# A change to a kernel

A Trainium2 kernel in Tile. Each change is traced through the code before it is run; then its result is given, and at the end why.

## The inputs

From the reference program:

~~~python
D_MODEL = 1024
BATCH = 1
SEQ = 256
DEPTH = 2
GRID_W = 64
EPS = 1e-6
NA_HEADS = 8
NA_HEAD_DIM = 64
NA_WIN_R = 8
NA_WIN_C = 16
NA_QCOLS = 16
NA_KCOLS = 2 * NA_WIN_C
GLA_HEADS = 4
GLA_DK = 64
GLA_DV = 128
GLA_GATE_RANK = 16
GLA_GATE_TAU = 16.0
GLA_CHUNK = 64
MLA_HEADS = 4
MLA_Q_RANK = 256
MLA_KV_RANK = 256
MLA_NOPE = 128
MLA_ROPE = 64
MLA_V = 128
MLA_QBLOCK = 128
ROPE_THETA = 10000.0
D_FF = 2816
N_BRANCH = 3
NA_W = NA_HEADS * NA_HEAD_DIM
GLA_QK_W = GLA_HEADS * GLA_DK
GLA_V_W = GLA_HEADS * GLA_DV
MLA_QK_HEAD = MLA_NOPE + MLA_ROPE
MLA_V_W = MLA_HEADS * MLA_V
IN_SPLITS = (NA_W, NA_W, NA_W,
             GLA_QK_W, GLA_QK_W, GLA_V_W, GLA_V_W, GLA_GATE_RANK, GLA_GATE_RANK,
             MLA_Q_RANK, MLA_KV_RANK, MLA_ROPE,
             N_BRANCH * D_MODEL)
D_IN = 6752
kernel_name = "hybrid_na_gla_mla_macaron_encoder"
~~~

The reference program's inputs, by name, type and shape:

~~~text
x: float32 [1, 256, 1024]
ffn1_norm: float32 [2, 1024]
ffn1_w1: float32 [2, 1024, 2816]
ffn1_w3: float32 [2, 1024, 2816]
ffn1_w2: float32 [2, 2816, 1024]
mix_norm: float32 [2, 1024]
w_in: float32 [2, 1024, 6752]
na_q_norm: float32 [2, 64]
na_k_norm: float32 [2, 64]
na_rpb: float32 [2, 8, 15, 31]
gla_gf_up: float32 [2, 16, 256]
gla_gf_bias: float32 [2, 256]
gla_gb_up: float32 [2, 16, 256]
gla_gb_bias: float32 [2, 256]
gla_out_norm: float32 [2, 128]
mla_cq_norm: float32 [2, 256]
mla_ckv_norm: float32 [2, 256]
mla_w_uq: float32 [2, 256, 768]
mla_w_ukv: float32 [2, 256, 1024]
mla_q_norm: float32 [2, 192]
mla_k_norm: float32 [2, 192]
w_br_na: float32 [2, 512, 1024]
w_br_gla: float32 [2, 512, 1024]
w_br_mla: float32 [2, 512, 1024]
w_out: float32 [2, 1024, 1024]
ffn2_norm: float32 [2, 1024]
ffn2_w1: float32 [2, 1024, 2816]
ffn2_w3: float32 [2, 1024, 2816]
ffn2_w2: float32 [2, 2816, 1024]
~~~

## The kernel

This version passes the check below. Parts that the changes do not touch are left out, as marked.

~~~python
import numpy as np
import concourse.bass as bass
import concourse.tile as tile
from concourse import mybir
F32 = mybir.dt.float32
F32R = mybir.dt.float32r
BF = mybir.dt.bfloat16
I32 = mybir.dt.int32
AF = mybir.ActivationFunctionType
ALU = mybir.AluOpType
AX = mybir.AxisListType
DEPTH = 2
D = 1024
SEQ = 256
DFF = 2816
NCH = DFF // 256
NB = DFF // 128
EPS = 1e-6
GATE0 = 416
GATEN = 408
SPLIT_AHEAD = 2
RAW_BUFS = 3
HL_BUFS = 4
S2_BUFS = 31
FIRST_R = 2
ROW = {}
# ... lines 27 to 30 left out
ROWN = _o
COL = {"naq": 0, "nak": 1, "gf": 2, "gb": 4}
COLN = 6
class Task:
    def __init__(self, gen, wait):
        self.gen, self.wait, self.done = gen, wait, False
def body(tc, T):
# ... lines 38 to 40 left out
    with ctx:
        ctx.enter_context(tc.manual_schedule())
        cst = ctx.enter_context(tc.tile_pool(name="cst", bufs=1))
        wp = ctx.enter_context(tc.tile_pool(name="wp", bufs=1))
        sp = ctx.enter_context(tc.tile_pool(name="sp", bufs=1))
        sm = ctx.enter_context(tc.tile_pool(name="sm", bufs=1))
        pp = ctx.enter_context(tc.tile_pool(name="pp", bufs=1, space=bass.MemoryType.PSUM))
        PE, ACT, DVE, POOL = nc.tensor, nc.scalar, nc.vector, nc.gpsimd
        def s2(shape=(128, 512), dt=F32):
            return sp.tile(list(shape), dt, name="s2", tag="s2", bufs=S2_BUFS)
        def small(n, dt=F32, tag="sm", bufs=24):
            return sm.tile([128, n], dt, name=tag, tag=tag, bufs=bufs)
        def bank(tag, bufs):
            return pp.tile([128, 512], F32, name=tag, tag=tag, bufs=bufs)
        acc_t = lambda: bank("acc", 4)
        tr_t = lambda: bank("ta", 4)
        at_t = lambda: bank("ta", 4)
        units = []
        for l in range(DEPTH):
            W = T["layers"][l]
            for c in range(NB):
                units.append((W["f1_w13"][c], 2048))
            for u in range(NCH):
                units.append((W["f1_w2"][u], 2048))
            def add(nm):
                for kh in range(2):
                    units.append((W["in_" + nm][kh], 2048))
            add("m")
            add("gr")
            add("r")
            units.append((W["uq"], 1536))
            add("nv")
            add("nq")
            units.append((W["ukv"], 2048))
            add("gv")
            add("nk")
            for j in range(2):
                units.append((W["in_qk"][j], 2048))
# ... lines 79 to 93 left out
        NU = len(units)
        raws, hls = {}, {}
        st = {"dma": 0, "hi": 0, "lo": 0, "next": 0}
        def dma_to(i):
            while st["dma"] <= min(i, NU - 1):
                j = st["dma"]
                ap, F = units[j]
                r = wp.tile([128, 2048], F32, name="raw", tag="raw", bufs=RAW_BUFS)
                if j == 0:
                    for q in range(4):
                        nc.sync.dma_start(out=r[:, q * 512:q * 512 + 512], in_=ap[:, q * 512:q * 512 + 512])
                else:
                    nc.sync.dma_start(out=r[:, :F], in_=ap)
                raws[j] = r
                st["dma"] += 1
        def half(p):
            j, h = divmod(p, 2)
            F = units[j][1]
            return j, h, slice(h * F // 2, (h + 1) * F // 2)
        def emit_hi():
            j, h, sl = half(st["hi"])
            dma_to(j)
            if h == 0:
                hls[j] = wp.tile([128, 2, 2048], F32R, name="hl", tag="hl", bufs=HL_BUFS)
            ACT.activation(out=hls[j][:, 0, sl], in_=raws[j][:, sl], func=AF.Copy)
            st["hi"] += 1
        def emit_lo():
            j, h, sl = half(st["lo"])
            hl, r = hls[j], raws[j]
            DVE.tensor_tensor(out=hl[:, 1, sl], in0=r[:, sl], in1=hl[:, 0, sl].bitcast(F32), op=ALU.subtract)
            st["lo"] += 1
            if h == 1:
                del raws[j]
                dma_to(j + RAW_BUFS)
        def split_to(n):
            n = min(n, 2 * NU)
            while st["lo"] < n:
                if st["hi"] == st["lo"]:
                    emit_hi()
                emit_lo()
        def unit():
            i = st["next"]
            st["next"] += 1
            split_to(2 * i + 3)
            return hls[i]
        def fill():
            lim = 2 * min(st["next"] + SPLIT_AHEAD, NU)
            while st["lo"] < st["hi"]:
                emit_lo()
            for _ in range(2 if st["hi"] < lim - 1 else 1):
                if st["hi"] < lim:
                    emit_hi()
        tasks = []
        def step(tk):
            try:
                tk.wait = next(tk.gen) or 1
            except StopIteration:
                tk.done = True
                tasks.remove(tk)
        def tick(fill_last=False):
            if not fill_last:
                fill()
            for tk in list(tasks):
                if tk.done:
                    continue
                tk.wait -= 1
                if tk.wait <= 0:
                    step(tk)
            if fill_last:
                fill()
        def spawn(gen, wait=1):
            tk = Task(gen, wait)
            tasks.append(tk)
            return tk
        def finish(tk):
            while not tk.done:
                step(tk)
        x = cst.tile([128, 2, D], F32, name="x")
        idt = cst.tile([128, 128], F32, name="idt")
        xT = cst.tile([128, 2, 2, 8, 128], F32R, name="xT")
        gates = cst.tile([128, 2, 2048], F32, name="gates")
        rope = cst.tile([128, 2, 2, 64], F32, name="rope")
        am = cst.tile([128, 64], I32, name="am")
        aT = [cst.tile([128, 2, 2, 128], F32, name=f"aT{t}") for t in range(2)]
        gcol = cst.tile([128, 8], F32, name="gcol")
        mhalf = cst.tile([128, 16], F32, name="mhalf")
        ones = cst.tile([128, 1], F32, name="ones")
        zT = cst.tile([32, 2, 256], F32R, name="zT")
        def load_consts():
            nc.gpsimd.dma_start(out=rope, in_=T["rope"])
            nc.gpsimd.dma_start(out=am, in_=T["am"])
            for t in range(2):
                POOL.memset(aT[t], 0.0)
        def load_gain(ap):
            g = small(8, tag="gain", bufs=2)
            nc.gpsimd.dma_start(out=g, in_=ap)
            return g
        params = {}
        def load_params(l):
            W = T["layers"][l]
            row = sp.tile([128, ROWN], F32, name="row", tag="row", bufs=1)
            nc.gpsimd.dma_start(out=row, in_=W["row"].partition_broadcast(128))
            col = sp.tile([128, COLN], F32, name="col", tag="col", bufs=2)
            nc.gpsimd.dma_start(out=col, in_=W["col"])
            gup = sp.tile([32, 512], F32, name="gup", tag="gup", bufs=1)
            nc.gpsimd.dma_start(out=gup, in_=W["gup"])
            params[l] = (row, col, gup)
        def junk(n):
            return sp.tile([128, 512], BF, name="junk", tag="junk", bufs=1)[:, :n]
        def rsqrt(ss, n, count, t=None):
            if t is None:
                DVE.tensor_scalar(ss[:, :n], ss[:, :n], 1.0 / count, EPS, op0=ALU.mult, op1=ALU.add)
            else:
                DVE.tensor_scalar(ss[:, :n], ss[:, :n], rs_sq[t, count], EPS, op0=ALU.mult, op1=ALU.add)
            r = small(n)
            POOL.tensor_tensor(out=r[:, :n], in0=ss[:, :n], in1=mhalf[:, :n], op=ALU.pow)
            if t is not None:
                DVE.tensor_scalar(r[:, :n], r[:, :n], rs_x[t], None, op0=ALU.mult)
            return r
        def split_bank(ps, hi, lo, n=512):
            ACT.activation(out=hi, in_=ps, func=AF.Copy)
            DVE.tensor_tensor(out=lo, in0=ps, in1=hi.bitcast(F32), op=ALU.subtract)
        rs_x = {}
        rs_sq, rs_b, ss_x = {}, {}, {}
        def xdst(t, h):
            return [xT[:, t, w, 4 * h:4 * h + 4, :].rearrange("p k n -> p (k n)") for w in range(2)]
        def norm_task(t, h, G):
            sl = slice(h * 512, h * 512 + 512)
# ... lines 222 to 227 left out
            for k in range(4):
                kk = 4 * h + k
                ACT.activation(out=xT[:, t, 0, kk, :], in_=ps[:, k * 128:(k + 1) * 128], func=AF.Copy,
                               scale=G[:, kk:kk + 1])
            for k in range(4):
                kk = 4 * h + k
                DVE.scalar_tensor_tensor(out=xT[:, t, 1, kk, :], in0=ps[:, k * 128:(k + 1) * 128],
                                         scalar=G[:, kk:kk + 1], in1=xT[:, t, 0, kk, :].bitcast(F32),
                                         op0=ALU.mult, op1=ALU.subtract)
            ACT.activation(out=junk(512), in_=x[:, t, sl], func=AF.Square, accum_out=ss_x[t][:, h:h + 1])
# ... lines 238 to 240 left out
        def rs_task(t):
            ss = ss_x[t]
            DVE.tensor_tensor(out=ss[:, 0:1], in0=ss[:, 0:1], in1=ss[:, 1:2], op=ALU.add)
            r = rs_x[t] = small(1)
            DVE.tensor_scalar(ss[:, 1:2], ss[:, 0:1], 1.0 / D, EPS, op0=ALU.mult, op1=ALU.add)
            POOL.tensor_tensor(out=r, in0=ss[:, 1:2], in1=mhalf[:, 0:1], op=ALU.pow)
            yield 1
            for count in (64, 256):
                q = rs_sq[t, count] = small(1)
                DVE.tensor_scalar(q, r, r, 1.0 / count, op0=ALU.mult, op1=ALU.mult)
        def rs_ready():
            for t in range(2):
                finish(rs_tk[t])
        def rs_bcast():
            rs_ready()
            ps = tr_t()
            for t in range(2):
                PE.transpose(ps[:, t * 128:t * 128 + 128], rs_x[t].to_broadcast([128, 128]), idt)
            o = rs_b["x"] = sp.tile([128, 256], F32, name="rsb", tag="rsb", bufs=1)
            ACT.activation(out=o, in_=ps[:, :256], func=AF.Copy)
        def start_first():
            POOL.memset(mhalf, -0.5)
            POOL.memset(ones, 1.0)
            ACT.activation(out=junk(1), in_=ones, func=AF.Copy)
            nc.scalar.dma_start(out=gcol, in_=T["gcol"])
            nc.gpsimd.dma_start(out=idt, in_=T["ident"])
            xr = [s2((128, 2, 256)) for _ in range(4)]
            for j in range(2):
                raws[j] = wp.tile([128, 2048], F32, name="raw", tag="raw", bufs=RAW_BUFS)
            for q in range(4):
                sl = slice(q * 512, q * 512 + 512)
                nc.sync.dma_start(out=xr[q], in_=T["xT"][:, 2 * q:2 * q + 2, :])
                nc.sync.dma_start(out=raws[0][:, sl], in_=units[0][0][:, sl])
            for p in range(2):
# ... lines 275 to 277 left out
            hl = hls[0] = wp.tile([128, 2, 2048], F32R, name="hl", tag="hl", bufs=HL_BUFS)
# ... lines 279 to 282 left out
            def part(acc, hl, ks, b):
                o = acc[b][:, :256].rearrange("p (t n) -> p t n", t=2)
                for k in ks:
                    a = k * 256 + b * 128
                    mm(o, hl[:, 0, a:a + 128], xT[:, :, 0, k, :], k == 0, False)
                    mm(o, hl[:, 0, a:a + 128], xT[:, :, 1, k, :], False, False)
                    mm(o, hl[:, 1, a:a + 128], xT[:, :, 0, k, :], False, k == 7)
            accs = [[at_t(), at_t()], [acc_t(), acc_t()]]
            raw0 = raws[0]
            for q in range(4):
                sl = slice(q * 512, q * 512 + 512)
                ks = (2 * q, 2 * q + 1)
                for k in ks:
                    ACT.activation(out=xT[:, :, 0, k, :], in_=xr[q][:, k % 2, :].rearrange("p (t n) -> p t n", t=2),
                                   func=AF.Copy, scale=gcol[:, k:k + 1])
                ACT.activation(out=hl[:, 0, sl], in_=raw0[:, sl], func=AF.Copy)
                for k in ks:
                    DVE.scalar_tensor_tensor(out=xT[:, :, 1, k, :],
                                             in0=xr[q][:, k % 2, :].rearrange("p (t n) -> p t n", t=2),
                                             scalar=gcol[:, k:k + 1], in1=xT[:, :, 0, k, :].bitcast(F32),
                                             op0=ALU.mult, op1=ALU.subtract)
                DVE.tensor_tensor(out=hl[:, 1, sl], in0=raw0[:, sl], in1=hl[:, 0, sl].bitcast(F32), op=ALU.subtract)
                for b in range(2):
                    part(accs[0], hl, ks, b)
            st["next"] = 2
            for p in range(2):
                split_to(3 + p)
                for b in range(2):
                    part(accs[1], hls[1], range(4 * p, 4 * p + 4), b)
                if p == 0:
                    split_to(4)
            split_to(6)
            for t in range(2):
                ss_x[t] = small(2)
                for h in range(2):
                    ACT.activation(out=junk(512), in_=x[:, t, h * 512:h * 512 + 512], func=AF.Square,
                                   accum_out=ss_x[t][:, h:h + 1])
            for t in range(2):
                rs_tk[t] = run(rs_task(t))
                step(rs_tk[t])
            return accs
        def X(hl, k, t):
            return xT[:, t, hl, k, :]
        def mm(out, lhsT, rhs, start, stop):
            PE.matmul(out=out, lhsT=lhsT, rhs=rhs, start=start, stop=stop, skip_group_check=True)
        def burst(acc, lh, hl, ks, t, N, start, stop, k0=0):
            n = len(ks)
            for i, k in enumerate(ks):
                a, b = (i + k0) * N, (i + k0 + 1) * N
                mm(acc, lh(0, k, t), hl[:, 0, a:b], start and i == 0, False)
                mm(acc, lh(0, k, t), hl[:, 1, a:b], False, False)
                mm(acc, lh(1, k, t), hl[:, 0, a:b], False, stop and i == n - 1)
        def run(g):
            return spawn(g)
        def drain(f, t, acc):
            g = f(t, acc)
            if g is None:
                return None
            return run(g)
        def dense8(N, evac, pre=None, between=None):
            tks = []
            if pre is not None:
                ua, ub = unit(), unit()
                for t in range(2):
                    for h in range(2):
                        finish(pre[t, h])
                    acc = acc_t()
                    burst(acc[:, :N], X, ua, range(4), t, N, True, False)
                    tick(t == 0)
                    burst(acc[:, :N], X, ub, range(4, 8), t, N, False, True)
                    tks.append(drain(evac, t, acc))
                    tick()
                return tks
            accs = [acc_t(), acc_t()]
            for kh in range(2):
                u = unit()
                for t in range(2):
                    if kh == 0 and between:
                        between(t)
                    burst(accs[t][:, :N], X, u, range(4 * kh, 4 * kh + 4), t, N, kh == 0, kh == 1)
                    if kh:
                        tks.append(drain(evac, t, accs[t]))
                    tick()
            return tks
        def wide_out(first, lhs, nu, done):
            accs = {}
            hold = []
            for u in range(nu):
                hl = unit()
                if u >= nu - 2:
                    hold.append((u, hl))
                    continue
                for t in range(2):
                    if u == 0:
                        accs[t] = (acc_t(), acc_t())
                    wide_burst(accs[t], lhs, u, hl, t, u == 0, False)
                    tick()
            for t in range(2):
                for h in range(2):
                    for u, hl in hold:
                        for kk in range(2):
                            a = kk * 1024 + h * 512
                            mm(accs[t][h], lhs(0, u, kk, t), hl[:, 0, a:a + 512], False, False)
                            mm(accs[t][h], lhs(0, u, kk, t), hl[:, 1, a:a + 512], False, False)
                            mm(accs[t][h], lhs(1, u, kk, t), hl[:, 0, a:a + 512], False, u == nu - 1 and kk == 1)
                    done(t, h, accs[t][h])
                    tick(True)
        def wide_burst(acc, lhs, u, hl, t, start, stop):
            for kk in range(2):
                s, e = start and kk == 0, stop and kk == 1
                for w in range(2):
                    for h in range(2):
                        mm(acc[h], lhs(0, u, kk, t), hl[:, w, kk * 1024 + h * 512:kk * 1024 + h * 512 + 512],
                           s and w == 0, False)
                for h in range(2):
                    mm(acc[h], lhs(1, u, kk, t), hl[:, 0, kk * 1024 + h * 512:kk * 1024 + h * 512 + 512], False, e)
        def ffn(norms, after, prefetch, first=None, out=None):
            uT = {}
            def tform(i, hl, t):
                acc = acc_t()
                burst(acc[:, :256], X, hl, range(8), t, 256, True, True)
                s = s2((128, 128))
                if not rs_tk[t].done and t not in rs_x:
                    step(rs_tk[t])
                ACT.activation(out=s, in_=acc[:, :128], func=AF.Silu, scale=rs_x[t])
                DVE.scalar_tensor_tensor(out=s, in0=acc[:, 128:256], scalar=rs_x[t], in1=s,
                                         op0=ALU.mult, op1=ALU.mult)
                return s
            def tr_task(us):
                ps = tr_t().rearrange("p (k t n) -> p k t n", k=2, t=2)
                for t in range(2):
                    for i in range(2):
                        PE.transpose(ps[:, i, t, :], us[i, t], idt)
                for i in range(2):
                    o = uT[i] = s2((128, 2, 256), F32R)
                    split_bank(ps[:, i].rearrange("p t n -> p (t n)"), o[:, 0, :], o[:, 1, :])
                return
                yield
            def fdrain(i, a, b=None):
                g = s2((128, 2, 256))
                rb = rs_b["x"]
                if b is None:
                    DVE.tensor_tensor(out=g, in0=a, in1=rb[:, None, :].to_broadcast([128, 2, 256]), op=ALU.mult)
                else:
                    DVE.tensor_tensor(out=g[:, 0, :], in0=a, in1=rb, op=ALU.mult)
                    DVE.tensor_tensor(out=g[:, 1, :], in0=b, in1=rb, op=ALU.mult)
                ACT.activation(out=g[:, 0, :], in_=g[:, 0, :], func=AF.Silu)
                yield 1
                DVE.tensor_tensor(out=g[:, 0, :], in0=g[:, 0, :], in1=g[:, 1, :], op=ALU.mult)
                o = uT[i] = s2((128, 2, 256), F32R)
                ACT.activation(out=o[:, 0, :], in_=g[:, 0, :], func=AF.Copy)
                yield 1
                DVE.tensor_tensor(out=o[:, 1, :], in0=g[:, 0, :], in1=o[:, 0, :].bitcast(F32), op=ALU.subtract)
            def fform(i):
                hl = unit()
                acc = acc_t().rearrange("p (b n) -> p b n", b=2)
                for b in range(2):
                    o = acc[:, b, :].rearrange("p (t n) -> p t n", t=2)
                    for k in range(8):
                        a = k * 256 + b * 128
                        mm(o, hl[:, 0, a:a + 128], xT[:, :, 0, k, :], k == 0, False)
                        mm(o, hl[:, 0, a:a + 128], xT[:, :, 1, k, :], False, False)
                        mm(o, hl[:, 1, a:a + 128], xT[:, :, 0, k, :], False, k == 7)
                    if b == 0:
                        tick()
                if i == (FIRST_R if first is not None else 2):
                    rs_bcast()
                    if first is not None:
                        for j in range(2):
                            drains[j] = run(fdrain(j, first[j][0][:, :256], first[j][1][:, :256]))
                        for j, a in held:
                            drains[j] = run(fdrain(j, a))
                if "x" in rs_b:
                    drains[i] = run(fdrain(i, acc))
                else:
                    held.append((i, acc))
                tick()
            us, drains, held = {}, {}, []
            if first is None:
                h2 = [unit(), unit()]
                for t in range(2):
                    finish(norms[t, 0])
                    finish(norms[t, 1])
                    for i in range(2):
                        us[i, t] = tform(i, h2[i], t)
                        tick(t == 0)
                utr = spawn(tr_task(us), 2)
            for i in range(2, NB):
                fform(i)
                if i == 4:
                    prefetch()
                    if first is not None:
                        load_consts()
                    if first is None:
                        finish(utr)
            def lhs(hl, u, kk, t):
                if 2 * u + kk in drains:
                    finish(drains.pop(2 * u + kk))
                return uT[2 * u + kk][:, hl, t * 128:t * 128 + 128]
            def done(t, h, acc):
                w = 512 if out is None else 256
                for a in range(0, 512, w):
                    sl = slice(h * 512 + a, h * 512 + a + w)
                    DVE.scalar_tensor_tensor(out=x[:, t, sl], in0=acc[:, a:a + w], scalar=0.5, in1=x[:, t, sl],
                                             op0=ALU.mult, op1=ALU.add)
                    if out is not None:
                        nc.sync.dma_start(out=out[t * 128:(t + 1) * 128, sl], in_=x[:, t, sl])
                if out is None:
                    after(t, h)
            wide_out(True, lhs, NCH, done)
        def mixer(l, norms, after, prefetch):
            W = T["layers"][l]
            row, col, gup = params.pop(l)
            R = {k: row[:, a:b] for k, (a, b) in ROW.items()}
            gqk_na = small(1)
            DVE.scalar_tensor_tensor(out=gqk_na, in0=col[:, 0:1], scalar=0.125, in1=col[:, 1:2],
                                     op0=ALU.mult, op1=ALU.mult)
            sg, cn, rl, nqk, nav, gvt, ssr = {}, {}, {}, {}, {}, {}, {}
            def pow_(ss, n):
                r = small(n)
                POOL.tensor_tensor(out=r[:, :n], in0=ss[:, :n], in1=mhalf[:, :n], op=ALU.pow)
                return r
            def mean(ss, n, count, t=None):
                DVE.tensor_scalar(ss[:, :n], ss[:, :n], 1.0 / count if t is None else rs_sq[t, count], EPS,
                                  op0=ALU.mult, op1=ALU.add)
            def ev_gr(t, acc):
                s = sg[t] = s2()
                ACT.activation(out=s, in_=acc, func=AF.Silu, scale=rs_x[t])
                POOL.tensor_tensor(out=s.rearrange("p (h v) -> p h v", h=4),
                                   in0=s.rearrange("p (h v) -> p h v", h=4),
                                   in1=R["gn"][:, None, :].to_broadcast([128, 4, 128]), op=ALU.mult)
            def ev_m(t, acc):
                ss = small(2)
                for j in range(2):
                    ACT.activation(out=junk(256), in_=acc[:, j * 256:j * 256 + 256], func=AF.Square,
                                   accum_out=ss[:, j:j + 1])
                mean(ss, 2, 256, t)
                r = pow_(ss, 2)
                yield 1
                DVE.tensor_scalar(r, r, rs_x[t], None, op0=ALU.mult)
                c = cn[t] = s2()
                for j, nm in enumerate(("cq", "ckv")):
                    sl = slice(j * 256, j * 256 + 256)
                    DVE.scalar_tensor_tensor(out=c[:, sl], in0=acc[:, sl], scalar=r[:, j:j + 1], in1=R[nm],
                                             op0=ALU.mult, op1=ALU.mult)
            cT = {}
            def c_task(deps):
                for d in deps:
                    finish(d)
                yield 1
                for j in range(2):
                    ps = tr_t().rearrange("p (k t n) -> p k t n", k=2, t=2)
                    for t in range(2):
                        for k in range(2):
                            PE.transpose(ps[:, k, t, :], cn[t][:, j * 256 + k * 128:j * 256 + k * 128 + 128], idt)
                    hi, lo = s2(dt=F32R), s2(dt=F32R)
                    split_bank(ps.rearrange("p k t n -> p (k t n)"), hi, lo)
                    cT[j] = (hi, lo)
                    yield 1
            def ev_r(t, acc):
                r = rl[t] = small(96, tag="rl", bufs=2)
                DVE.tensor_scalar(r, acc[:, :96], rs_x[t], None, op0=ALU.mult)
                ACT.activation(out=gates[:, t, :GATE0], in_=acc[:, 96:512], func=AF.Copy, scale=rs_x[t])
                ssr[t] = small(1)
                ACT.activation(out=junk(64), in_=r[:, :64], func=AF.Square, accum_out=ssr[t])
            def ev_g(g):
                def f(t, acc):
                    a = GATE0 + g * GATEN
                    ACT.activation(out=gates[:, t, a:a + GATEN], in_=acc[:, :GATEN], func=AF.Copy, scale=rs_x[t])
                return f
            def ev_nqk(nm):
                def f(t, acc):
                    sq = s2()
                    ACT.activation(out=sq, in_=acc, func=AF.Square)
                    ss = small(8)
                    DVE.tensor_reduce(out=ss, in_=sq.rearrange("p (h d) -> p h d", h=8), axis=AX.X, op=ALU.add)
                    mean(ss, 8, 64, t)
                    r = pow_(ss, 8)
                    yield 1
                    DVE.tensor_scalar(r, r, rs_x[t], None, op0=ALU.mult)
                    o = nqk[nm, t] = s2()
                    DVE.tensor_tensor(out=o.rearrange("p (h d) -> p h d", h=8),
                                      in0=acc.rearrange("p (h d) -> p h d", h=8),
                                      in1=r[:, :, None].to_broadcast([128, 8, 64]), op=ALU.mult)
                return f
            def ev_copy(dst):
                def f(t, acc):
                    dst[t] = s2()
                    ACT.activation(out=dst[t], in_=acc, func=AF.Copy, scale=rs_x[t])
                return f
            def ev_v(t, acc):
                v = s2()
                ACT.activation(out=v, in_=acc, func=AF.Copy, scale=rs_x[t])
                yield 3
                for j in range(4):
                    if t == 0:
                        nav[j] = s2()
                    k0 = min(max(16 * j - 8, 0), 32)
                    for r in range(2):
                        nc.sync.dma_start(out=nav[j][64 * t + 32 * r:64 * t + 32 * r + 32, :],
                                            in_=v[64 * r + k0:64 * r + k0 + 32, :])
            yT = {}
            def normalise(P, sums):
                rs = small(2)
                DVE.reciprocal(rs, sums)
                for t in range(2):
                    (POOL if t else DVE).tensor_scalar(P[:, t, :], P[:, t, :], rs[:, t:t + 1], None, op0=ALU.mult)
            def p_trans(P):
                ps = tr_t().rearrange("p (b t n) -> p b t n", b=2, t=2)
                for t in range(2):
                    for b in range(2):
                        PE.transpose(ps[:, b, t, :], P[:, t, b * 128:b * 128 + 128], idt)
                hi, lo = s2((128, 2, 256), F32R), s2((128, 2, 256), F32R)
                split_bank(ps.rearrange("p b t n -> p b (t n)"), hi, lo)
                return hi, lo
            def ysplit(ps, key, j):
                hi, lo = s2(dt=F32R), s2(dt=F32R)
                split_bank(ps, hi, lo)
                yT[key, j] = (hi, lo)
            def four(src, base):
                ps = tr_t().rearrange("p (k t n) -> p k t n", k=2, t=2)
                for t in range(2):
                    for k in range(2):
                        a = base + k * 128
                        PE.transpose(ps[:, k, t, :], src[t][:, a:a + 128], idt)
                return ps.rearrange("p k t n -> p k (t n)")
            naT = {}
            def na_tr(nm, deps):
# ... lines 611 to 613 left out
                for j in range(2):
                    ps = four([nqk[nm, 0], nqk[nm, 1]], j * 256)
                    o = naT[nm, j] = s2((128, 2, 256))
                    if nm == "q":
                        ACT.activation(out=o.rearrange("p k (c r) -> p k r c", r=4),
                                       in_=ps.rearrange("p k (r c) -> p k r c", r=4), func=AF.Copy, scale=gqk_na)
                    else:
                        DVE.tensor_copy(o, ps)
                    yield 1
            def na_chain(deps):
# ... lines 624 to 626 left out
                def bias_load(p):
                    if p < 4:
                        bias[p] = s2((128, 2, 2, 128))
                        nc.sync.dma_start(out=bias[p], in_=W["bias"][p])
# ... lines 631 to 633 left out
                for i in range(4 + 2):
                    if i < 4:
                        bias_load(i + 1)
                        q, k = naT["q", i // 2], naT["k", i // 2]
                        ps = [at_t()[:, :256].rearrange("p (g n) -> p g n", g=2) for _ in range(2)]
                        for g in range(2):
                            for s in range(2):
# ... lines 641 to 648 left out
                        P = s2((128, 2, 2, 128))
                        Ps[i], sums[i] = P, sm_
                        b = bias.pop(i)
                        for s in range(2):
                            for g in range(2):
                                DVE.tensor_tensor_reduce(out=P[:, s, g, :], in0=ps[s][:, g, :], in1=b[:, s, g, :],
                                                         scale=1.0, scalar=-3.0e38, op0=ALU.add, op1=ALU.max,
                                                         accum_out=m[:, 2 * s + g:2 * s + g + 1])
                        DVE.tensor_scalar(m, m, -1.0, None, op0=ALU.mult)
# ... lines 658 to 663 left out
                    if i >= 2:
                        p = i - 2
                        ps = at_t()
                        PT = PTs.pop(p)
                        for j in range(4):
# ... lines 669 to 678 left out
                    if i < 4:
                        rs = small(4)
                        DVE.reciprocal(rs, sums[i])
                        P4 = Ps[i].rearrange("p s g n -> p (s g) n")
                        POOL.tensor_tensor(out=P4, in0=P4, in1=rs[:, :, None].to_broadcast([128, 4, 128]), op=ALU.mult)
                    if 1 <= i < 5:
                        P = Ps.pop(i - 1)
# ... lines 686 to 689 left out
                        PT = PTs[i - 1] = s2((128, 2, 2, 128))
                        if i % 2:
                            ACT.activation(out=PT, in_=ps, func=AF.Copy)
                        else:
                            DVE.tensor_copy(PT, ps)
                    yield 1
# ... lines 696 to 713 left out
            def ev_ukv(t, accs):
                ss = small(4)
                for h in range(4):
                    a = accs[h // 2]
                    ACT.activation(out=junk(128), in_=a[:, (h % 2) * 256:(h % 2) * 256 + 128], func=AF.Square,
                                   accum_out=ss[:, h:h + 1])
                DVE.tensor_scalar(ss, ss, ssr[t], None, op0=ALU.add)
                mean(ss, 4, 192)
                r = pow_(ss, 4)
                mv[t] = s2(dt=F32R), s2(dt=F32R)
                for j in range(2):
                    v = accs[j].rearrange("p (h n) -> p h n", h=2)[:, :, 128:]
                    vh, vl = (a.rearrange("p (h n) -> p h n", h=4)[:, 2 * j:2 * j + 2, :] for a in mv[t])
                    ACT.activation(out=vh, in_=v, func=AF.Copy)
                    DVE.tensor_tensor(out=vl, in0=v, in1=vh.bitcast(F32), op=ALU.subtract)
                yield 1
# ... lines 730 to 736 left out
            def up_proj(j, N, ev, tks):
                hl = unit()
                def go(t):
                    accs = [at_t(), at_t()]
                    for c in range(2):
                        acc = accs[c]
# ... lines 743 to 753 left out
            def mla_chain(deps):
# ... lines 755 to 757 left out
                for t in range(2):
# ... lines 759 to 761 left out
                    sn = rope[:, t, 1, :]
                    POOL.tensor_tensor(out=tm[:, :, :32], in0=r8[:, :, 32:],
                                       in1=sn[:, None, :32].to_broadcast([128, 8, 32]), op=ALU.mult)
                    POOL.tensor_tensor(out=tm[:, :, 32:], in0=r8[:, :, :32],
                                       in1=sn[:, None, 32:].to_broadcast([128, 8, 32]), op=ALU.mult)
                yield 1
                for j in range(2):
# ... lines 769 to 772 left out
                    if j == 0:
                        for t in range(2):
                            r8, cosb = mr[t], rope[:, t, 0, None, :].to_broadcast([128, 8, 64])
                            DVE.tensor_tensor(out=r8, in0=r8, in1=cosb, op=ALU.mult)
                            DVE.tensor_tensor(out=r8, in0=r8, in1=tms[t], op=ALU.add)
                    yield 1
                mrf = [mr[t].rearrange("p h d -> p (h d)") for t in range(2)]
                for nm in ("q", "k"):
                    ps = four(mrf, 0 if nm == "q" else 256)
                    hi, lo = mT[nm, "r"] = s2((128, 2, 256), F32R), s2((128, 2, 256), F32R)
                    split_bank(ps, hi, lo)
# ... lines 784 to 786 left out
                for i in range(2 + 2):
                    if i < 2:
                        ps = [at_t().rearrange("p (t n) -> p t n", t=2) for _ in range(2)]
                        for t in range(2):
                            tt = slice(t * 128, t * 128 + 128)
# ... lines 792 to 808 left out
                        for s in range(2):
                            h = 2 * i + s
                            P = Ps[h] = s2((128, 2, 256))
# ... lines 812 to 816 left out
                    if i >= 2:
                        p = i - 2
                        ps = at_t().rearrange("p (k n) -> p k n", k=2)
                        for s in range(2):
                            h = 2 * p + s
                            PT = PTs.pop(h)
# ... lines 823 to 838 left out
            def gla_gates():
# ... lines 840 to 846 left out
                for d in range(2):
                    ps = at_t().rearrange("p (k n) -> p k n", k=2)
                    for k in range(2):
                        a = d * 256 + k * 128
# ... lines 851 to 854 left out
                    for k in range(2):
                        DVE.tensor_scalar(y[:, k, :], ps[:, k, :], col[:, 2 + 2 * d + k:3 + 2 * d + k], None, op0=ALU.add)
                    yield 1
                for d in range(2):
# ... lines 859 to 865 left out
                keep = s2()
                POOL.memset(keep, 1.0)
                POOL.memset(keep.rearrange("p (c n) -> p c n", n=64)[:, :, 0], 0.0)
                for d in range(2):
                    y, lt = Y[d], L[d]
# ... lines 871 to 873 left out
                    if d == 0:
                        DVE.tensor_tensor_scan(lf, keep, yf, 0.0, op0=ALU.mult, op1=ALU.add)
                    else:
                        rev = lambda a: bass.AP(tensor=a.tensor, offset=a.offset + 511, ap=[a.ap[0], [-1, 512]])
                        DVE.tensor_tensor_scan(rev(lf), keep, rev(yf), 0.0, op0=ALU.mult, op1=ALU.add)
                    l8 = lt.rearrange("p k (c n) -> p (k c) n", c=4)
                    y8 = y.rearrange("p k (c n) -> p (k c) n", c=4)
                    last = (63, 0)[d]
                    DVE.tensor_tensor(out=y8, in0=l8[:, :, last:last + 1].to_broadcast([128, 8, 64]), in1=l8,
                                      op=ALU.subtract)
                    yield 1
# ... lines 885 to 894 left out
            def gla_chain(deps):
                for d in deps:
                    finish(d)
                for d in range(2):
                    DVE.scalar_tensor_tensor(out=E[d], in0=gqk["q"], scalar=0.125, in1=E[d], op0=ALU.mult, op1=ALU.mult)
                    DVE.tensor_tensor(out=L[d], in0=L[d], in1=gqk["k"], op=ALU.mult)
                    POOL.tensor_tensor(out=Y[d], in0=Y[d], in1=gqk["k"], op=ALU.mult)
                    yield 1
                for t in range(2):
                    tt = slice(t * 128, t * 128 + 128)
                    pa = [at_t()[:, :256].rearrange("p (d k n) -> p d k n", d=2, k=2) for _ in range(2)]
                    for d in range(2):
                        for k in range(2):
# ... lines 908 to 912 left out
                    for s in range(2):
                        for cc in range(2):
                            p = slice(cc * 64, cc * 64 + 64)
                            o = aT[t][p, s, :, p]
                            ACT.activation(out=o, in_=pa[s][p, 0], func=AF.Copy)
                            DVE.copy_predicated(o, am[p, None, :].to_broadcast([64, 2, 64]), pa[s][p, 1])
                    yield 1
                kT = {}
                for t in range(2):
# ... lines 922 to 925 left out
                    kT[t] = s2((128, 2, 2, 128))
                    ACT.activation(out=kT[t], in_=ps, func=AF.Copy)
                yield 1
                S = {}
                where = {(0, 0): (0, 0), (0, 2): (0, 1), (1, 2): (0, 2), (0, 1): (1, 0), (1, 3): (1, 1), (1, 1): (1, 2)}
                for k in range(2):
                    pe = [at_t().rearrange("p (c n) -> p c n", c=4) for _ in range(2)]
                    for i in range(3):
                        for s in range(2):
# ... lines 935 to 941 left out
                    for d in range(2):
                        cs = (0, 1, 2) if d == 0 else (3, 2, 1)
                        Sn = S[d, k] = s2((128, 3, 128))
                        for i, c in enumerate(cs):
                            par, slot = where[d, c]
                            if i == 0:
                                DVE.tensor_copy(Sn[:, 0, :], pe[par][:, slot, :])
                            else:
                                DVE.scalar_tensor_tensor(out=Sn[:, i, :], in0=Sn[:, i - 1, :],
                                                         scalar=dec[d][:, k * 4 + c:k * 4 + c + 1],
                                                         in1=pe[par][:, slot, :], op0=ALU.mult, op1=ALU.add)
                    yield 1
                yield 1
                ys = {}
                for t in range(2):
                    po = [at_t().rearrange("p (k n) -> p k n", k=4) for _ in range(2)]
                    for k in range(2):
                        for s in range(2):
                            h = 2 * k + s
                            mm(po[s][:, k, :], aT[t][:, s, k, :], gvt[t][:, h * 128:h * 128 + 128], True, False)
                        for s in range(2):
                            r = slice(s * 64, s * 64 + 64)
                            for c, d in ((0, 1), (1, 0), (1, 1)) if t == 0 else ((2, 0), (3, 0), (2, 1)):
                                cc = c % 2
                                mm(po[s][cc * 64:cc * 64 + 64, k, :], E[d][r, k, c * 64:c * 64 + 64],
# ... lines 967 to 1003 left out
            for j, nm in enumerate(("q", "k")):
                hl = unit()
                acc = acc_t().rearrange("p (b n) -> p b n", b=2)
                for b in range(2):
                    o = acc[:, b, :].rearrange("p (t n) -> p t n", t=2)
                    for k in range(8):
                        a = k * 256 + b * 128
                        mm(o, hl[:, 0, a:a + 128], xT[:, :, 0, k, :], k == 0, False)
                        mm(o, hl[:, 0, a:a + 128], xT[:, :, 1, k, :], False, False)
                        mm(o, hl[:, 1, a:a + 128], xT[:, :, 0, k, :], False, k == 7)
                    if b == 0:
                        tick()
                gqk[nm] = s2((128, 2, 256))
                DVE.tensor_tensor(out=gqk[nm], in0=acc, in1=rs_b["x"][:, None, :].to_broadcast([128, 2, 256]),
                                  op=ALU.mult)
                tick()
# ... lines 1020 to 1024 left out
            def sig_task():
                for q in range(4):
                    for t in range(2):
                        sl = slice(q * 512, q * 512 + 512)
                        ACT.activation(out=gates[:, t, sl], in_=gates[:, t, sl], func=AF.Sigmoid)
                        yield 1
            sig_tk = spawn(sig_task())
            late = {}
            def ev_late(h):
                def f(t, acc):
                    late[h, t] = s2()
                    ACT.activation(out=late[h, t], in_=acc, func=AF.Sigmoid, scale=rs_x[t])
                return f
# ... lines 1038 to 1040 left out
            def branch(i, key):
                lh = lambda hl, k, t: yT[key, k // 2][hl][:, (k % 2) * 256 + t * 128:(k % 2) * 256 + t * 128 + 128]
                for h in range(2):
                    hl = unit()
                    for t in range(2):
                        acc = acc_t()
                        burst(acc, lh, hl, range(4), t, 512, True, True)
                        if i < 2:
                            g = gates[:, t, i * 1024 + h * 512:i * 1024 + h * 512 + 512]
                        else:
                            g = late.pop((h, t))
                        if i == 0:
                            m = mixed[h, t] = s2()
                            DVE.tensor_tensor(out=m, in0=acc, in1=g, op=ALU.mult)
                        else:
                            m = mixed[h, t]
                            DVE.tensor_tensor(out=g, in0=acc, in1=g, op=ALU.mult)
                            e = DVE if i == 2 else POOL
                            e.tensor_tensor(out=m, in0=m, in1=g, op=ALU.add)
                        if i == 2:
                            mt[h, t] = spawn(mix_task(h, t), 2)
                        tick()
            def mix_task(h, t):
                m = mixed.pop((h, t))
                ps = tr_t()
                for k in range(4):
                    PE.transpose(ps[:, k * 128:k * 128 + 128], m[:, k * 128:k * 128 + 128], idt)
                split_bank(ps, *xdst(t, h))
                return
                yield
# ... lines 1071 to 1076 left out
            def lhs(hl, u, kk, t):
                finish(mt[u // 2, t])
                return X(hl, 2 * u + kk, t)
            def done(t, h, acc):
                sl = slice(h * 512, h * 512 + 512)
                DVE.tensor_tensor(out=x[:, t, sl], in0=acc, in1=x[:, t, sl], op=ALU.add)
                after(t, h)
            wide_out(True, lhs, 4, done)
        def spawner(ap, into, params_of=None):
            G = []
            def f(t, h):
                into[t, h] = spawn(norm_task(t, h, G[0]), 1)
            def prefetch():
                G.append(load_gain(ap))
                if params_of is not None:
                    load_params(params_of)
            return f, prefetch
        first = start_first()
        n = None
        for l in range(DEPTH):
            W = T["layers"][l]
            nm, n2 = {}, {}
            ffn(n, *spawner(W["gm"], nm, l), first=first if l == 0 else None)
            mixer(l, nm, *spawner(W["g2"], n2))
            if l + 1 < DEPTH:
                n = {}
                ffn(n2, *spawner(T["layers"][l + 1]["g1"], n))
            else:
                ffn(n2, None, lambda: None, out=T["out"])
def _tok(a):
    return np.ascontiguousarray(a)
def _k4(w):
    n = w.shape[1]
    return _tok(w.reshape(2, 4, 128, n).transpose(0, 2, 1, 3).reshape(2, 128, 4 * n))
def _kt(w, kk):
    k, n = w.shape
    return _tok(w.reshape(k // (128 * kk), kk, 128, n).transpose(0, 2, 1, 3).reshape(k // (128 * kk), 128, kk * n))
def _rel_index():
    j, q, p = np.arange(4)[:, None, None], np.arange(64)[:, None], np.arange(128)
    r, c = q % 4, 16 * j + q // 4
    k0 = np.clip(16 * j - 8, 0, 32)
    kr, kc = p // 32, k0 + p % 32
    c0 = np.clip(c - 8, 0, 48)
    ok = (kc >= c0) & (kc < c0 + 16)
    dr = np.broadcast_to(kr - r + 7, ok.shape)
    dc = np.clip(kc - c + 15, 0, 30)
    return dr, dc, ok
def _rope():
    half = 32
    import jax
    import jax.numpy as jnp
    with jax.default_device(jax.devices("cpu")[0]):
        inv = 10000.0 ** (-jnp.arange(half, dtype=jnp.float32) / half)
        ang = jnp.arange(SEQ, dtype=jnp.float32)[:, None] * inv[None, :]
        cos, sin = np.asarray(jnp.cos(ang)), np.asarray(jnp.sin(ang))
    a = np.stack([np.concatenate([cos, cos], 1), np.concatenate([-sin, sin], 1)], 1)
    return _tok(a.reshape(2, 128, 2, 64).transpose(1, 0, 2, 3)).astype(np.float32)
def layout(inp):
    A = {}
    A["x"] = _tok(inp["x"].reshape(SEQ, D))
    A["xT"] = _tok(inp["x"].reshape(SEQ, 8, 128).transpose(2, 1, 0))
    A["gcol"] = _tok(inp["ffn1_norm"][0].reshape(8, 128).T)
    A["ident"] = np.eye(128, dtype=np.float32)
# ... lines 1140 to 1143 left out
    for l in range(DEPTH):
# ... lines 1145 to 1178 left out
        col[:, 0] = np.tile(inp["na_q_norm"][l], 2)
        col[:, 1] = np.tile(inp["na_k_norm"][l], 2)
# ... lines 1181 to 1190 left out
_OUTS = [((1, SEQ, D), "float32")]
def kernel(**inputs):
# ... lines 1193 to 1196 left out
    T = {"layers": [{} for _ in range(DEPTH)]}
    for name, a in arrays.items():
        ap = nc.dram_tensor("in_" + name, a.shape, mybir.dt.from_np(a.dtype), kind="ExternalInput").ap()
        if name[0] == "l" and name[2] == "_":
            T["layers"][int(name[1])][name[3:]] = ap
        else:
            T[name] = ap
    T["out"] = nc.dram_tensor("out_x", (SEQ, D), F32, kind="ExternalOutput").ap()
# ... lines 1205 to 1209 left out
~~~

## The check

Each version is built for the chip and then run in the instruction-level simulator with its race detector on. The run must end, and the outputs must be finite and agree with the reference within bounds. A version can fail by a data race, a semaphore race, a deadlock, NaN or inf, wrong values, a read of memory that it has not written, or a refusal by the build. The simulator fills memory that was never written with NaN and refuses most reads of bytes that still belong to an earlier tile. Tile gives a tile its slot at its first write; tiles of one tag take their slots in the order in which the code first writes them, while other ready work may be reordered; a deadlock over slots is found when the kernel is built. The race detector takes semaphore waits and drains, with what follows from them, as order. Queue order serves between TensorE's matmuls and transposes, except in the row-tile case below; on another engine it does not order a compute instruction's write after an earlier compute instruction's read, whatever the distance. It also counts as data races, when nothing orders them, two engines on one PSUM bank and 32-partition quadrant, reads included; two matmuls from different row tiles of one tiling mode into one bank and quadrant; and two Pool instructions in which different Q7 cores both read or both write the same 16 partitions, the cores being counted from each operand's start partition. A wait on an engine's compute instruction covers its earlier compute instructions. Most reads of SBUF or PSUM bytes last written under another tensor's name are refused, padding included.

## Change 1, to the kernel above

~~~diff
--- before.py
+++ after.py
@@ -422,7 +422,11 @@
                 g = s2((128, 2, 256))
                 rb = rs_b["x"]
                 if b is None:
-                    DVE.tensor_tensor(out=g, in0=a, in1=rb[:, None, :].to_broadcast([128, 2, 256]), op=ALU.mult)
+                    for j in range(2):
+                        ACT.activation(out=g[:, j, :], in_=a[j][:, 256:], func=AF.Copy)
+                        DVE.tensor_tensor(out=g[:, j, :], in0=a[j][:, :256], in1=g[:, j, :], op=ALU.add)
+                    POOL.tensor_tensor(out=g, in0=g, in1=rb[:, None, :].to_broadcast([128, 2, 256]), op=ALU.mult)
+                    yield 1
                 else:
                     DVE.tensor_tensor(out=g[:, 0, :], in0=a, in1=rb, op=ALU.mult)
                     DVE.tensor_tensor(out=g[:, 1, :], in0=b, in1=rb, op=ALU.mult)
@@ -435,14 +439,14 @@
                 DVE.tensor_tensor(out=o[:, 1, :], in0=g[:, 0, :], in1=o[:, 0, :].bitcast(F32), op=ALU.subtract)
             def fform(i):
                 hl = unit()
-                acc = acc_t().rearrange("p (b n) -> p b n", b=2)
+                acc = [acc_t() if i % 2 else at_t() for _ in range(2)]
                 for b in range(2):
-                    o = acc[:, b, :].rearrange("p (t n) -> p t n", t=2)
+                    o = acc[b].rearrange("p (w t n) -> p w t n", w=2, t=2)
                     for k in range(8):
                         a = k * 256 + b * 128
-                        mm(o, hl[:, 0, a:a + 128], xT[:, :, 0, k, :], k == 0, False)
-                        mm(o, hl[:, 0, a:a + 128], xT[:, :, 1, k, :], False, False)
-                        mm(o, hl[:, 1, a:a + 128], xT[:, :, 0, k, :], False, k == 7)
+                        both = xT[:, :, :, k, :].rearrange("p t w n -> p w t n")
+                        mm(o, hl[:, 0, a:a + 128], both, k == 0, False)
+                        mm(o[:, 0], hl[:, 1, a:a + 128], xT[:, :, 0, k, :], False, k == 7)
                     if b == 0:
                         tick()
                 if i == (FIRST_R if first is not None else 2):
~~~

### Trace

1. The hunks.
- Hunk 1, `fdrain`, branch `b is None`: the single multiply becomes, per `j`, a ScalarE copy of `a[j][:, 256:]` into `g[:, j, :]` and a VectorE add of `a[j][:, :256]`, then a Pool multiply by `rb`, then one more `yield 1`. Touches tag `s2`, tag `rsb`, PSUM tags `acc` and `ta`.
- Hunk 2, `fform`: `acc` becomes two whole banks, tag `acc` for odd `i` and tag `ta` for even `i`. One matmul of 512 columns replaces the two `hl[:, 0]` matmuls, and the `hl[:, 1]` matmul writes `o[:, 0]`.

2. Operands of the new matmuls. `xT` is `[128, 2, 2, 8, 128]`, so `t` steps 2048 elements and `w` steps 1024. `both` is the pattern `[w: 1024 x 2][t: 2048 x 2][n: 1 x 128]`. That is three free dims, all inside the 4096-element row. The output `o` is 2·2·128 = 512 fp32, exactly one 2 KiB bank, the limit in the Trainium skill, "PSUM — Partial Sum Buffer". The operand dtypes remain F32R. No illegal operand is visible.

3. Accumulation bits. At `k == 0` the first matmul carries start and writes all 512 columns on 128 partitions, so every bit is cleared and then set. `mm(o[:, 0], ...)` adds on columns 0 to 255, whose bits are set. For k = 1 to 7 both matmuls add. Each `b` has its own bank, so no start clears another open group. Columns 0 to 255 hold Whi·xhi + Wlo·xhi and columns 256 to 511 hold Whi·xlo. Their sum equals the three old terms.

4. The drain's values and engines. `a[j]` is a list entry of shape `[128, 512]`, and `g[:, j, :]` is `[128, 256]`. The ScalarE copy writes `g[:, j, :]` before the add reads it. The add has one PSUM input and one SBUF input. ScalarE and VectorE read the same bank, but the add depends on the copy through `g`, which orders the pair. The Pool multiply has only SBUF operands, `g` and `rb`, all starting at partition 0. `rb` is written by the copy in `rs_bcast` before any drain is spawned. The arithmetic closes.

5. PSUM slots at layer 0, first `ffn`. Tags: `bank("acc", 4)` and `bank("ta", 4)`, where `tr_t` and `at_t` share `ta`. `start_first` holds `accs = [[at_t(), at_t()], [acc_t(), acc_t()]]`, which gives ta slots 0 and 1 and acc slots 0 and 1, all written by `part`. Lines 275 to 277 and 279 to 282 of `start_first` are left out and are not guessed at. These four tiles are read only by `fdrain(j, first[j][0][:, :256], first[j][1][:, :256])`.

6. Trip i = 2 with `first` set. `2 % 2` is 0, so both banks come from `at_t()`, giving ta slots 2 and 3. They are first written by the b = 0 and b = 1 matmul loops. Tag `ta` now has four live tiles. In the passing code this trip took one `acc` bank, which left two ta slots free. Next, `i == FIRST_R` holds with `FIRST_R = 2`, and `rs_bcast()` runs `ps = tr_t()` and `PE.transpose(ps[:, t * 128:t * 128 + 128], ...)`. This is the fifth `ta` tile, written after the other four in code order. Does any of the four free up without it?

7. Releases.
- ta slots 0 and 1 (`first[0]`) are last read by `DVE.tensor_tensor(out=g[:, 0, :], in0=a, in1=rb, op=ALU.mult)` and its twin on `b`. Both take `rb = rs_b["x"]`, written by `ACT.activation(out=o, in_=ps[:, :256], func=AF.Copy)`, which reads the fifth tile. These two slots cannot free before the fifth tile has a slot.
- ta slots 2 and 3 (trip 2) are last read in the new branch by the copy and the add, and neither takes `rb`, because the multiply has moved to Pool on `g`. By data alone they could free without the fifth tile. They need only an `s2` slot for `g`.

8. Can the trip-2 drain run early? The spawn order is `drains[0]`, `drains[1]`, then `drains[2]`, and `tick()` steps them in list order. So `g` of drain 0, then `g` of drain 1, then `g` of drain 2 are first written in that code order, and all carry tag `s2`. Tiles of one tag are first written in code order. The first write of drain 0's `g` is the multiply by `rb`. The copy into drain 2's `g` therefore cannot precede it, even if other work is reordered. The chain is:
- the transpose needs a `ta` slot;
- a slot needs drain 2's copy and add, or drain 0's multiplies;
- drain 2's copy follows the first write of drain 0's `g`;
- that write needs `rb`;
- `rb` needs the transpose.

The cycle is closed. The body also runs under `tc.manual_schedule()`. If code order is kept per engine, the ScalarE `rsb` copy stands ahead of drain 2's copy on a strict FIFO queue, which gives the same cycle. The argument above does not depend on that reading.

9. Later `ffn` calls, `first is None`. Trip 2 again takes two `ta` banks. `utr = spawn(tr_task(us), 2)` has its wait drop to 1 at the tick after b = 0, so it has not yet run at `rs_bcast`. That call takes the third `ta` tile, and `tr_task` takes the fourth at the closing tick. Earlier `ta` tiles from `norm_task` are read by their own ScalarE and VectorE instructions, with part of that task left out. Four tiles fit here.

10. Middle and last trips. Trip 3 takes two `acc` banks and trip 4 two `ta` banks. Each drain's PSUM reads are emitted at the closing tick of its own trip, so the same tag comes round two trips later with its slots releasable. Trip 21 uses `acc`. `wide_out` then takes four `acc` banks, which free once drains 19 and 21 have read. The extra `yield 1` only delays `uT[i]`, and `lhs` covers it with `finish(drains.pop(2 * u + kk))`. It may keep about one more `g` alive against `S2_BUFS = 31`. The layer-0 cycle comes earlier than any such pressure.

11. Weighing. Operands, accumulation bits and values check out, and no unordered access was found. The one certain fault is the slot cycle on tag `ta` at trip i = 2 of the first `ffn`: five tiles are wanted from four banks, and every release depends on the fifth. It holds on every schedule that keeps first writes of a tag in code order. A deadlock over slots is found when the kernel is built, so it should appear before any simulation. The forecast is a deadlock reported by the build.

Verdict before the run: it deadlocks (chance of passing: 7 in 100).

### Result

The version deadlocked.

~~~text
DeadlockException: Deadlock detected!
Tile ta_317 (needed by I-318, InstMatmult from kernel.py::258) is waiting for a slot of tag 'ta' (without tag= or offset=, a tile's tag is its name) of pool 'pp' (bufs=4); all of that tag's slots are held by ta_111, ta_112, ta_272, ta_273.
Tile raw_360 (needed by I-361, InstDMACopy from kernel.py::106) is waiting for a slot of tag 'raw' (without tag= or offset=, a tile's tag is its name) of pool 'wp' (bufs=3); all of that tag's slots are held by raw_218, raw_249, raw_323.
If the tiles on a line above must be live at the same time, raise bufs= for their tag or give some of them another tag.
  line 1209, in kernel: with tile.TileContext(nc) as tc:
~~~

## Trying a fix

Steps 6 to 8 found this fault: ta_317 is the tile of `rs_bcast`, ta_111 and ta_112 belong to `first[0]`, ta_272 and ta_273 to trip 2. raw_360 likely stalls behind it. Even trips need tag `acc`, which keeps two whole banks per trip.

~~~diff
--- before.py
+++ after.py
@@ -440,5 +440,5 @@
             def fform(i):
                 hl = unit()
-                acc = [acc_t() if i % 2 else at_t() for _ in range(2)]
+                acc = [at_t() if i % 2 else acc_t() for _ in range(2)]
                 for b in range(2):
                     o = acc[b].rearrange("p (w t n) -> p w t n", w=2, t=2)
~~~

Trip 2 now fills the two `acc` slots beside `first[1]`, and `rs_bcast` takes the third `ta` slot. Trip 3 gets one free `ta` slot and reuses one that the drains or the `rsb` copy release. Later calls put `rs_bcast` and `tr_task` in `ta` before trip 3, both read by then. `wide_out` reuses `acc` after trip 20's drain. The remaining risk is a fault hidden until now, such as `s2` pressure from the extra yield against 31 slots; it looks small. Chance of passing: 87 in 100.

The patched version passed the check.

The run confirms that the slot cycle is gone and that no fault hid behind it in the check; the patched version was not run on a chip. The patch cures the fault and keeps both hunks with two banks per trip. It adds no order beyond the waits for the slots that it reassigns. "Even trips need tag `acc`" is too wide: the cycle is shown only for trip 2 of the first `ffn`, and swapping any other trip is not proven necessary.

## Why change 1 failed

The rule that decides the case is Tile's: a tile takes its slot at its first write, and tiles of one tag are first written in code order. So when all of a tag's slots are held and every holder's last reader waits on the tile that asks for one, none ever frees. Before the change trip 2 took one `acc` bank, so `ps` of `rs_bcast` was the third tile on the four slots of `ta`.

On a chip. The build stops while the instructions are being ordered, so no program exists and nothing reaches a chip.

The trace in hindsight. Steps 6 to 8 decided it, and they hold. Step 5 passed over left-out lines of `start_first`; the four holders in the message fit its two `ta` tiles and the two of step 6. Step 8 gave two orders that block drain 2, `s2` first-write order and ScalarE queue order; the message does not say which applied. Steps 9 and 10 counted slots for the original alternation, and step 9 rested partly on left-out `norm_task` lines. The patched version runs the alternation with the tags swapped, and passes. It keeps the lines of steps 2 to 4 and the extra `yield 1`, which settles those for the simulator, and the `S2_BUFS` doubt at the build.

To carry over. When a change widens a PSUM accumulator or moves it to another tag, count that tag's live tiles on every trip that differs, the first above all, including those held over from a prologue and those taken through another helper with the same tag. If the count exceeds `bufs`, check whether any holder's last read can be issued before the waiting tile is written.
